# A change to a kernel

A Trainium2 kernel in raw Bass. Each change is traced through the code before it is run; then its result is given, and at the end why.

## The inputs

From the reference program:

~~~python
D_MODEL = 2048
BATCH = 1
SEQ = 512
DEPTH = 1
MEM_LEN = 256
A_HEADS = 6
A_HEAD_DIM = 128
A_KV_RANK = 256
IDX_HEADS = 16
IDX_DIM = 64
TOPK_MAX = 256
Q_BLOCK = 128
B_HEADS = 12
B_KV_HEADS = 2
B_HEAD_DIM = 64
WINDOW = 128
BAND_BLOCK = 128
C_HEADS = 4
C_HEAD_DIM = 128
NUM_BUCKETS = 32
MAX_DISTANCE = 128
EPS = 1e-6
A_WIDTH = A_HEADS * A_HEAD_DIM
B_WIDTH = B_HEADS * B_HEAD_DIM
B_KV_WIDTH = B_KV_HEADS * B_HEAD_DIM
C_WIDTH = C_HEADS * C_HEAD_DIM
N_BRANCH = 3
IN_SIZES = (A_WIDTH, A_KV_RANK, IDX_HEADS * IDX_DIM, IDX_DIM, IDX_HEADS, A_WIDTH,
            B_WIDTH, B_KV_WIDTH, B_KV_WIDTH, B_WIDTH,
            C_WIDTH, C_WIDTH,
            N_BRANCH * D_MODEL)
IN_COLS = sum(IN_SIZES)
HEAD_DIM = 64
MIX_WIDTH = D_MODEL
N_HEADS_A = (MIX_WIDTH // 2) // HEAD_DIM
N_HEADS_B = (MIX_WIDTH // 2) // HEAD_DIM
WIDTH_A = N_HEADS_A * HEAD_DIM
WIDTH_B = N_HEADS_B * HEAD_DIM
IN_WIDTH = 4 * WIDTH_A + 4 * WIDTH_B
T5_MAX_DISTANCE = 1024
GRID_W = 64
NA_ROWS = 8
def setup_inputs(seed=0):
    out = dict(first_inputs(seed))
    for name, value in second_inputs(seed + 1).items():
        if name != "x":
            out[name + "_2"] = value
    return out
def setup_inputs(seed=0):
    import zlib
    import numpy as np
    out = dict(_drawn_inputs(seed))
    spreads = {}
    factors = {'norm_g': 4.299,
     'kv_norm_g': 8.0,
     'idx_k_ln_g': 7.492,
     'idx_k_ln_b': 8.0,
     'q_norm_a': 8.0,
     'k_norm_a': 8.0,
     'q_norm_b': 8.0,
     'k_norm_b': 8.0,
     'sinks_b': 27.52,
     'mem_norm_g': 8.0,
     'q_norm_c': 8.0,
     'k_norm_c': 8.0,
     'gate_bias': 8.0,
     't5_bias_2': 7.757,
     'na_rpb_2': 6.154,
     'ln_bias_2': 2.842}
    for name, (base, spread) in spreads.items():
        noise = np.random.default_rng([zlib.crc32(name.encode()), seed]).standard_normal(out[name].shape)
        drawn = base * np.exp(spread * noise) if base else spread * noise
        out[name] = __import__('jax').numpy.asarray(drawn.astype(out[name].dtype))
    for name, factor in factors.items():
        out[name] = (out[name] * factor).astype(out[name].dtype)
    return out
~~~

## The kernel

This version passes the check below. Parts that the changes do not touch are left out, as marked.

~~~python
from contextlib import ExitStack
import numpy as np
import concourse.bass as bass
from concourse import mybir
F32 = mybir.dt.float32
F32R = mybir.dt.float32r
ACT = mybir.ActivationFunctionType
ALU = mybir.AluOpType
AX = mybir.AxisListType
P = 128
D, T, MEM = 2048, 512, 256
KT = D // P
# ... lines 13 to 37 left out
CON = {}
_at = 0
for _n, _w in (("ident", 128), ("ones", 128), ("aident", 128), ("heads", 78), ("pick", 6), ("nmask", 128)):
# ... lines 41 to 70 left out
def constants():
    con = np.zeros((P, N_CON), np.float32)
    eye = np.eye(P, dtype=np.float32)
    con[:, slice(*CON["ident"])] = eye
# ... lines 75 to 82 left out
    for half in range(2):
        pick[[32 * half, 64 + 32 * half], half] = 1.0
# ... lines 85 to 94 left out
def build_kernel(nc, wst, xt_in, mem_in, par_in, con_in, pos_in, tab1_in, tab2_in, rpb_in, lng_in, lnb_in, out):
# ... lines 96 to 111 left out
    with ctx:
# ... lines 113 to 117 left out
        def sb_at(name, shape, at, dt=F32):
            return nc.alloc_sbuf_tensor_at(name, shape, dt, offset=at)
        def sem(name):
            return ctx.enter_context(nc.semaphore(name))
        KB = 1024
        W_AT, RA, RB, Y = region(48 * KB), region(64 * KB), region(64 * KB), region(0)
# ... lines 124 to 126 left out
        act_a = [sb_at(f"act_a{i}", [P, KT, T], RA + 32 * KB * i, F32R) for i in range(2)]
# ... lines 128 to 136 left out
        sq_r = [sb_at(f"sq_r{i}", [P, 2 * T], RA + 32 * KB + 4 * KB * i) for i in range(4)]
        warm = sb_at("warm", [P, 256], RA + 44 * KB)
        row_sums = [sb_at(f"row_sums{i}", [P, 256], Y + 22 * KB + KB * i) for i in range(2)]
        raw_m = w_raw + [sb_at(f"raw_m{i}", [P, CK * GC], RA + 8 * KB * i) for i in range(2)]
        hi_m = w_hi + [sb_at(f"hi_m{i}", [P, CK * GC], RA + 16 * KB + 8 * KB * i, F32R) for i in range(2)]
        lo_m = w_lo + [sb_at(f"lo_m{i}", [P, CK * GC], RA + 48 * KB + 8 * KB * i, F32R) for i in range(2)]
# ... lines 143 to 158 left out
        v_nat = sb_at("v_nat", [P, TB, A_W], RB + 12 * KB)
        kt_c = sb_at("kt_c", [P, HEADS_C, MEM], RB + o + 20 * KB)
        sq_w = sb_at("sq_w", [P, 1024], RB + o + 28 * KB)
        score = sb_at("score", [P, TB, T], RB)
        qb1 = [sb_at(f"qb1{i}", [P, T], RB + 8 * KB + 2 * KB * i) for i in range(2)]
        kb1 = [sb_at(f"kb1{i}", [P, T], RB + 12 * KB + 2 * KB * i) for i in range(2)]
        vb1 = [sb_at(f"vb1{i}", [P, TB, P], RB + 16 * KB + 2 * KB * i) for i in range(2)]
        gb1 = [sb_at(f"gb1{i}", [P, T], RB + 20 * KB + 2 * KB * i) for i in range(2)]
        bb1 = [sb_at(f"bb1{i}", [P, 2 * ROW_B - P], RB + 24 * KB + 3 * KB * i) for i in range(2)]
        qkvg = [[sb_at(f"qkvg{i}{c}", [P, T], RA + 2 * KB * (4 * i + c)) for c in range(4)] for i in range(2)]
        b2 = [sb_at(f"b2_{i}", [P, 896], RA + (16, 56)[i // 2] * KB + 3584 * (i % 2)) for i in range(4)]
        nl = [sb_at(f"nl{i}", [P, 8, 64], RA + 24 * KB + 2 * KB * i) for i in range(2)]
        nb = [sb_at(f"nb{i}", [P, 4, 8, 32], (RA + 28 * KB if i < 2 else Y) + 4 * KB * (i % 2)) for i in range(4)]
# ... lines 172 to 177 stand in the diff
        ln_b = sb_at("ln_b", [P, D], RA + 40 * KB)
        w_hi_x = [sb_at("w_hi_x0", [P, CK * GC], RA + 48 * KB, F32R), sb_at("w_hi_x1", [P, CK * GC], Y, F32R)]
        w_lo_x = [sb_at("w_lo_x0", [P, CK * GC], RA + 56 * KB, F32R), sb_at("w_lo_x1", [P, CK * GC], Y + 8 * KB, F32R)]
        last_hi_w = [w_hi[0], w_hi_x[0], w_hi_x[1], w_hi[1]]
        last_lo_w = [w_lo[0], w_lo_x[0], w_lo_x[1], w_lo[1]]
        stage = [sb_at(f"stage{i}", [P, 2, T], Y + 4 * KB * i) for i in range(2)]
        prob = sb_at("prob", [P, 4, T], Y + 8 * KB)
        prob_t = [sb_at(f"prob_t{i}", [P, 4, P], Y + 16 * KB + 2 * KB * i) for i in range(2)]
        o_st = [sb_at(f"o_st{i}", [P, T], Y + 20 * KB + 2 * KB * i) for i in range(2)]
        rbc = sb_at("rbc", [P, T], Y + 16 * KB)
        rdiag = sb_at("rdiag", [P, TB, P], Y + 18 * KB)
        tr_h = [sb_at(f"tr_h{i}", [P, T], Y + 20 * KB + 2 * KB * i) for i in range(2)]
        sq_q = sb_at("sq_q", [P, 2, T], Y + 8 * KB)
# ... lines 191 to 238 left out
        ident = con[:, CON["ident"][0]:CON["ident"][1]]
        ones = con[:, CON["ones"][0]:CON["ones"][1]]
        aident = con[:, CON["aident"][0]:CON["aident"][1]]
        bank = [ctx.enter_context(nc.psum_tensor(f"bank{i}", [P, 512], F32)) for i in range(8)]
# ... lines 243 to 281 left out
        pv2_ready, o2_ready = sem("pv2_psum"), sem("o2_ready")
# ... lines 283 to 292 left out
        vt_psum, vt_ready, vw_ready = sem("v_tok_psum"), sem("v_tok_ready"), sem("v_windows")
# ... lines 294 to 355 left out
        def unit_of(step, cc):
            return 4 * step + (cc - 4)
        def evac_act(step, half):
            return 2 * step + (52 + half)
        def turns_done(kind, step, part):
            return step if kind == "A2" else 2 * step + (part - 9)
        def evac_dve(step, half):
            return 2 * step + (28 + half)
        PARTS_1 = ((0, 3), (3, 6), (6, 10), (10, 14), (14, 15), (15, 16))
        PARTS_2 = ((0, 4), (4, 8), (14, 15), (8, 10), (10, 14), (15, 16))
        Y_LOADS = (0, 1, 3, 4)
        def q_rows(att, dst, src):
            if att == "N2":
                return (dst.rearrange("p (b r c) -> p b r c", b=4, r=8),
                        src.rearrange("p (r b c) -> p b r c", b=4, r=8))
# ... lines 371 to 382 stand in the diff
            return 16 * step + (16 - 16 * par)
        KV_BANK = (0, 2)
        Q_BANK, T_BANK, O_BANK, V_BANK = (2, 3), (4, 5), 6, 7
        BAND0 = lambda k: 0 if tb_of(k) else P
        block = ctx.enter_context(nc.Block())
        @block.sync
        def _(sp):
            def weights(c):
                if c >= 4:
                    sp.wait_ge(lo_ready, c - 3 if c < 10 else c - 1)
                extra = c < 8 and c % 4 >= 2
                sp.dma_start((raw_m[c % 4] if c < 8 else w_raw[c % 2])[:], wst[c])\
                    .then_inc((wm_loaded if extra else w_loaded)[c % 2], 16)
# ... lines 396 to 460 left out
        def _(pe):
# ... lines 462 to 474 left out
            def mem_chunk(c, between=None):
                for kt in range(4):
# ... lines 477 to 482 left out
                    elif c < 4 or kt == 0:
# ... lines 484 to 528 left out
            for c in range(C_X, C_X + 4):
# ... lines 530 to 539 left out
                elif c == C_X + 1:
# ... lines 541 to 553 left out
            for kt in range(2):
                for b in range(TB):
                    last = pe.transpose(bank[4 + kt][:, b * P:(b + 1) * P], ckv_n[:, b, kt * P:(kt + 1) * P], ident)
# ... lines 557 to 560 left out
            for kind in range(2):
                chunk_ready(pe, C_KVUP + kind)
                for b in range(TB):
# ... lines 564 to 569 left out
                    for half in range(2):
                        for kt in range(2):
                            last = mm3(pe, bank[KV_BANK[u % 2] + half][:, 0:384], ckv_t[0][:, kt, b * P:(b + 1) * P],
                                       ckv_t[1][:, kt, b * P:(b + 1) * P], wt(w_hi[kind], kt, half * 384, 384, A_W),
                                       wt(w_lo[kind], kt, half * 384, 384, A_W), start=(kt == 0), stop=(kt == 1))
                    last.then_inc(chunk_used if b == TB - 1 else kv_psum, 1)
                if kind == 0:
                    for b in range(TB):
                        last = pe.transpose(bank[4][:, 80 * b:80 * b + 80], ik_f[:, b * P:(b + 1) * P], ident[0:80, 0:80])
                    last.then_inc(sp_t, 1)
            def turn_short_keys():
                pe.wait_ge(sp_c, 1)
                for b in range(TB):
                    last = pe.transpose(bank[6][:, b * P:(b + 1) * P], ik_d[:, b, :, :].rearrange("p a c -> p (a c)"), ident)
                last.then_inc(sp_t, 1)
                pe.wait_ge(sp_c, 2)
                for kv in range(2):
                    for b in range(TB):
                        last = pe.transpose(bank[4 + kv][:, b * P:(b + 1) * P],
                                            kb_n[:, b, kv, :, :].rearrange("p a c -> p (a c)"), ident)
                last.then_inc(sp_t, 1)
            def turn_keys(blocks):
                pe.wait_ge(sp_c, 3)
                for b in blocks:
                    pe.wait_ge(sp_o, 3 + max(b - 1, 0))
                    for h in range(HEADS_A):
                        bk = 4 + 2 * (b % 2) + h // 4
                        last = pe.transpose(bank[bk][:, (h % 4) * P:(h % 4 + 1) * P], k_nat[:, b, h * P:(h + 1) * P], ident)
# ... lines 598 to 605 left out
            def turn_mem_keys():
                pe.wait_ge(sp_c, 4)
                pe.wait_ge(sp_o, 6)
                for h in range(HEADS_C):
                    for b in range(2):
                        at = (h % 2) * 256 + b * P
                        last = pe.transpose(bank[4 + h // 2][:, at:at + P], mem_kn[:, b, h * P:(h + 1) * P], ident)
                last.then_inc(sp_t, 1)
            def ssq(i, s):
# ... lines 615 to 617 left out
                for half in range(2):
                    for n in range(2):
                        r = 64 * n + 32 * half
                        last = pe.matmul(bank[4][r:r + 32, 0:256], con[:, at:at + 32], sq_q[:, n, 256 * half:256 * half + 256],
                                         start=(j == 0), stop=(j == 7), skip_group_check=True)
                last.then_inc(qssq, 1)
            def turn_ssq():
                pe.wait_ge(qcp, 1)
                for b in range(2):
                    last = pe.transpose(bank[5][:, b * P:(b + 1) * P], ssq_rows[:, b * P:(b + 1) * P], ident)
# ... lines 628 to 663 left out
            def idx_units(t, par):
                pe.wait_ge(i_rel, 6 * t + 6)
                for j in range(3):
                    tb = 3 - j
                    for e in range(2):
                        half = slice(64 * e, 64 * e + 64)
                        pe.matmul(bank[2 + 3 * e + j][:, 0:P * (tb + 1)], qb1[par][half, tb * P:(tb + 1) * P],
                                  ik_t[half, 0:P * (tb + 1)], start=True, stop=True).then_inc(i_psum, 1)
# ... lines 672 to 688 left out
            def qk(kind, it, k, q, kk):
                u, tb = 4 * it + k, tb_of(k)
                if kind == "B":
# ... lines 692 to 694 left out
                    for e in range(2):
                        half = slice(64 * e, 64 * e + 64)
                        pe.matmul(bank[Q_BANK[e]][:, 256 * (k % 2) + c0:256 * (k % 2) + 256], q[half, tb * P:(tb + 1) * P],
                                  kk[half, (tb - 1) * P + c0:(tb + 1) * P], start=True, stop=True)\
                            .then_inc((half_done, s_ready)[e], 1)
                else:
                    pe.wait_ge(l_ready, u - 1 if k else u)
                    w = width_of(kind, k)
                    pe.matmul(bank[Q_BANK[k % 2]][:, 0:w], q[:, tb * P:(tb + 1) * P], kk[:, 0:w], start=True, stop=True)\
                        .then_inc(s_ready, 1)
            def turn(kind, it, k):
# ... lines 706 to 708 left out
                for b in blocks_of(kind, k):
                    last = pe.transpose(bank[T_BANK[k % 2]][:, b * P:(b + 1) * P], prob[:, k, b * P:(b + 1) * P], ident)
                last.then_inc(t_ready, 1)
            def pv(kind, it, k, v):
# ... lines 713 to 716 left out
                pt = prob_t[k % 2]
                if kind == "B":
                    for e_ in range(2):
                        bs = [b for b in blocks_of(kind, k) if b // 2 == e_]
                        for b in bs:
                            last = pe.matmul(bank[O_BANK][64 * e_:64 * e_ + 64, tb * P:(tb + 1) * P],
                                             v[:, tb - 1 + b % 2, 64:128], pt[:, b, :], start=(b == bs[0]), stop=(b == bs[-1]))
                else:
                    bs = blocks_of(kind, k)
                    for b in bs:
                        last = pe.matmul(bank[O_BANK][:, tb * P:(tb + 1) * P], v[:, b, :], pt[:, b, :],
# ... lines 728 to 730 left out
            def att1_part(kind, it, hs, par):
# ... lines 732 to 735 left out
                elif hs == 1:
# ... lines 737 to 741 left out
                elif kind == "B":
# ... lines 743 to 747 left out
                elif hs == 2:
# ... lines 749 to 803 left out
                    rows_t(pe, c, range(6), act_a, (2 * s, 2 * s + 1))
                    if c == 1 and last_tiles:
                        pe.wait_ge(up_hi, 8)
                        pe.wait_ge(up_lo, 9)
                    rows_t(pe, c, range(6, 8), act_a, (2 * s, 2 * s + 1)).then_inc(chunk_used, 1)
            pe.wait_ge(up_ev, 26)
            pe.wait_ge(up_hi, 7)
            pe.wait_ge(up_lo, 8)
            for s in range(2):
                wo_group(0, s, last_tiles=(s == 0))
            with pe.Fori(1, 4) as i:
                for s in range(2):
                    wo_group(i, s)
# ... lines 817 to 823 stand in the diff
                    if kind == "A2":
                        tb = tb_of(cc)
# ... lines 826 to 832 stand in the diff
                slot, off = at2(kind, cc)
                for e in range(2):
                    pe.wait_ge(p2_ready, 2 * u + (e + 1))
                    for b in range(n):
                        c = slice(off + b * P, off + (b + 1) * P)
                        last = pe.transpose(turn_bank(kind, cc, e)[:, c], prob[:, 2 * slot + e, c], ident)
                    last.then_inc(t2_ready, 1)
            def pv2(kind, step, cc, par):
                u, n = unit_of(step, cc), 4 if kind == "A2" else 2
                c = tb_of(cc) if kind == "A2" else cc
                pe.wait_ge(pt2_dve, u + 1)
                pe.wait_ge(pt2_act, u + 1)
                if cc == 0:
                    if not (isinstance(step, int) and step == 1):
                        pe.wait_ge(o2_ready, step - 1)
                if cc == 0 or (cc == 2 and kind != "A2"):
                    pe.wait_ge(vt_ready, turns_done(kind, step, cc // 2))
                for b in range(n):
                    for e in range(2):
                        vb = b if kind == "A2" else 2 * cc + b
                        last = pe.matmul(bank[O_BANK][64 * e:64 * e + 64, c * P:(c + 1) * P],
                                         v_tok[par][:, vb, 64 * e:64 * e + 64], turned_to(kind, cc, e)[:, at2(kind, cc)[1] // P + b, :],
                                         start=(b == 0), stop=(b == n - 1), skip_group_check=True)
                if cc == 3:
                    last.then_inc(pv2_ready, 1)
            def v_turn(kind, step, par, part):
                if part == 0 and kind == "A2":
                    pe.wait_ge(ev_dve, evac_dve(step - 1, 1))
                    if not (isinstance(step, int) and step == 1):
                        pe.wait_ge(vt_ready, step - 1)
# ... lines 863 to 874 stand in the diff
            pe.wait_ge(x1l_s, 7)
            def all_turned(u):
                pe.wait_ge(pt2_dve, u)
                pe.wait_ge(pt2_act, u)
            def beat(before, step, cc, par):
                if cc % 2 == 0:
                    if cc == 0:
                        pe.wait_ge(ev_act, evac_act(step - 1, 0))
                        pe.wait_ge(ev_dve, evac_dve(step - 1, 0))
                    if cc or before:
                        all_turned(unit_of(step, cc))
                    for c in (cc, cc + 1):
                        qk2("A2", step, c, par)
                    if cc:
                        for c in (0, 1):
                            pv2("A2", step, c, par)
                    elif before:
                        for c in (2, 3):
                            pv2(before, step - 1, c, 1 - par)
                else:
                    for c in (cc - 1, cc):
                        turn2("A2", step, c)
                    if cc == 1:
                        v_turn("A2", step, par, 0)
            def merged_burst(before, step, half, par):
# ... lines 900 to 923 stand in the diff
                    return
# ... lines 925 to 943 stand in the diff
                    return
                if cc >= 2 and kind:
                    pv2(kind, step, cc - 2, par)
                elif cc < 2 and before:
                    pv2(before, step - 1, cc + 2, 1 - par)
                if cc >= 1 and kind:
                    turn2(kind, step, cc - 1)
                elif cc == 0 and before:
                    turn2(before, step - 1, 3)
                if kind and cc == 1:
                    v_turn(kind, step, par, 0)
                if kind == "N2" and cc == 2:
                    v_turn(kind, step, par, 1)
# ... lines 957 to 976 left out
            pair_step(9, 0, "M2", "A2")
            with pe.Fori(0, 3) as i:
                pair_step(2 * i + 10, 1, "M2", "M2")
                pair_step(2 * i + 11, 0, "M2", "M2")
# ... lines 981 to 997 left out
            burst("N2", "M2", 16, 0, 1)
            pe.wait_ge(ev_act, evac_act(15, 1))
            pe.wait_ge(ev_dve, evac_dve(15, 1))
            for cc in range(1, 5):
# ... lines 1002 to 1004 left out
                if cc < 4:
                    burst("N2", "M2", 16, cc, 1)
            for cc in range(2):
                burst(None, "N2", 17, cc, 0)
            pe.drain().then_inc(barrier, 1)
            pe.wait_ge(l2_ready, 128)
            def out_group(n_out, s):
                if n_out == 1:
                    pe.wait_ge(o2_ready, 16)
# ... lines 1014 to 1016 left out
                if n_out:
                    pe.wait_ge(x1_scaled, n_out)
                    for b in range(TB):
                        for n in range(4):
                            pe.matmul(bank[4 * s + b][:, n * P:(n + 1) * P], xw[s][:, n, b * P:(b + 1) * P], ident,
# ... lines 1022 to 1037 left out
            for b in range(TB):
# ... lines 1039 to 1041 left out
                for n in range(4):
                    pe.matmul(dst[:, n * P:(n + 1) * P], xw[1][:, n, b * P:(b + 1) * P], ident,
# ... lines 1044 to 1055 left out
        def _(act):
            for first, n in ((e_ready, 8), (pt_act, 4), (i_rel, 6), (x1h_s, 2), (ev_act, 3)):
                act.sem_inc(first, n)
            def copy(dst, src, **kw):
                return act.activation(dst, src, ACT.Copy, **kw)
# ... lines 1061 to 1075 left out
            def square(q):
                if q >= 4:
                    act.wait_ge(x_s[q - 4], 16)
                    src = x_raw[:, 2 * (q - 4):2 * (q - 4) + 2, :]
                else:
                    src = mem_raw[:, 2 * q:2 * q + 2, :]
                if q >= 4:
                    act.wait_ge(sq_used, q - 3)
                act.activation(sq_r[q % 4][:], src.rearrange("p a b -> p (a b)"), ACT.Square).then_inc(sq_s, 1)
            def mem_out(kv):
                act.wait_ge(chunk_used, 4 * kv + 4)
                act.wait_ge(rs_s, 2)
                dst = (mem_kn, mem_vn)[kv]
                act.activation(dst[:, 1, :], bank[2 * kv + 1][:], ACT.Identity, scale=rstd[:, 2:3]).then_inc(ev_act, 1)
# ... lines 1090 to 1244 left out
            def turned_act(kind, it, k):
                act.wait_ge(t_ready, 4 * it + k + 1)
                if kind == "B" and not tb_of(k):
                    for b in (1, 3):
                        last = copy(prob_t[1][:, b, :], bank[T_BANK[1]][:, b * P:(b + 1) * P])
                else:
                    n = len(blocks_of(kind, k))
                    last = copy(prob_t[1][:, 0:n, :], bank[T_BANK[1]][:, 0:n * P].rearrange("p (a b) -> p a b", b=P))
                last.then_inc(pt_act, 1)
            def att_act(kind, it, hs, sink):
# ... lines 1255 to 1257 left out
                elif kind == "B":
# ... lines 1259 to 1262 left out
                    elif hs == 3:
                        turned_act(kind, it, 3)
                elif hs == 1:
# ... lines 1266 to 1268 left out
                elif hs == 2:
# ... lines 1270 to 1274 left out
            def mix_item(kind, it0, i, par, last=False):
                it = 2 * i + (it0 + par)
                g = 2 * i + (G_MIX + 6 + it0 + par)
                for hs in range(4):
# ... lines 1279 to 1283 left out
                    elif hs == 2:
# ... lines 1285 to 1314 left out
                    copy(act_b[0][:, bass.ds(4 * i + 2 * s, 2), :], stage[s][:]).then_inc(x1h_s, 1)
            def exp2(kind, step, cc):
                u, w = unit_of(step, cc), 512 if kind == "A2" else 256
                slot, off = at2(kind, cc)
                for e in range(2):
                    pr = prob[:, 2 * slot + e, off:off + w]
                    act.wait_ge(m2_ready, 2 * u + (e + 1))
                    act.activation(pr, pr, ACT.Exp, bias=nmx[:, cc, e:e + 1], accum_out=rs[:, cc, e:e + 1]).then_inc(e2_ready, 1)
            def turned2_act(kind, step, cc):
                n = 2 if kind == "N2" else 4
                act.wait_ge(t2_ready, 2 * unit_of(step, cc) + 2)
                copy(turned_to(kind, cc, 1)[:, 0:n, :],
                     turn_bank(kind, cc, 1)[:, 0:n * P].rearrange("p (a b) -> p a b", b=P))\
                    .then_inc(pt2_act, 2 if kind == "M2" else 1)
# ... lines 1329 to 1335 stand in the diff
            def y_hi(p):
                k0, k1 = PARTS_2[p]
                act.wait_ge(y_loaded[Y_LOADS.index(p)], 32)
                copy(act_b[0][:, k0:k1, :], o_raw[:, k0:k1, :]).then_inc(oh_s, 1)
            def burst_act(kind, before, step, cc, par):
                if kind == "A2":
                    for c in (cc, cc + 1) if cc % 2 == 0 else (cc - 1, cc):
                        (turned2_act if cc % 2 else exp2)(kind, step, c)
                    if cc == 1:
# ... lines 1345 to 1365 stand in the diff
                if kind == "N2" and cc == 2:
                    v_turned(kind, step, par, 1)
            def pair_step(step, par, kind, before, new, final=False):
                for cc in range(4):
                    g = 2 * step + (G_IN2 + cc // 2)
                    if kind:
                        split_hi(act, 2 * g + (cc % 2 + 1), 1 - cc % 2)
                    burst_act(kind, before, step, cc, par)
                    if new:
                        if not kind:
                            split_hi(act, 2 * g + (cc % 2 + 1), 1 - cc % 2)
                        if cc == 1:
                            summed(g)
                            dst, src = q_rows(new, qkvg[1 - par][0][:], bank[0][:])
                            copy(dst, src, scale=HD2 ** -0.5).then_inc(ev_act, 1)
                        elif cc == 3:
# ... lines 1382 to 1393 left out
            pair_step(8, 1, "A2", "A2", "N2")
            pair_step(9, 0, "M2", "A2", "N2")
            with act.Fori(0, 2) as i:
                pair_step(2 * i + 10, 1, "M2", "M2", "N2")
                pair_step(2 * i + 11, 0, "M2", "M2", "N2")
            pair_step(14, 1, "M2", "M2", "N2")
            pair_step(15, 0, "M2", "M2", "N2", final=True)
            split_hi(act, 2 * G_OUT2 + 1, 1)
            for cc in range(4):
                burst_act("N2", "M2", 16, cc, 1)
# ... lines 1404 to 1406 left out
            burst_act(None, "N2", 17, 0, 0)
# ... lines 1408 to 1434 left out
        def _(dve):
# ... lines 1436 to 1438 left out
            def scaled(dst, src, by):
                return dve.tensor_scalar(dst, src, by, None, ALU.mult)
# ... lines 1441 to 1452 left out
            def mem_out(kv):
                dve.wait_ge(chunk_used, 4 * kv + 4)
                dve.wait_ge(rs_s, 2)
                scaled((mem_kn, mem_vn)[kv][:, 0, :], bank[2 * kv][:], rstd[:, 0:1]).then_inc(ev_dve, 1)
# ... lines 1457 to 1497 left out
            for b in range(TB):
                last = scaled(rdiag[:, b, :], ident, rsk[:, 2 * b:2 * b + 1])
# ... lines 1500 to 1527 left out
            def link(ins):
                n_sp[0] += 1
                ins.then_inc(sp_v, 1)
# ... lines 1531 to 1544 left out
            def sum_sq(src, heads, dim, c0=0):
                sq = sq_w[:, 0:heads * dim].rearrange("p (h d) -> p h d", d=dim)
                link(dve.tensor_tensor(sq, src, src, ALU.mult))
# ... lines 1548 to 1613 left out
            for b in range(TB):
                for kv in range(2):
                    for e in range(2):
                        last = scaled(kb_n[:, b, kv, e, :], bkv_n[:, b, 64 * kv:64 * kv + 64], rsk[:, 2 * b + kv:2 * b + kv + 1])
# ... lines 1618 to 1635 left out
            for kv in range(2):
                last = scaled(kt_b[:, kv, :], bank[4 + kv][:], pcol("k_b"))
# ... lines 1638 to 1732 left out
            def soft_a(kind, it, k, rqc=None, par=0, nsink=None):
                u, tb = 4 * it + k, tb_of(k)
                w, dst, src = width_of(kind, k), prob[:, k, :], bank[Q_BANK[k % 2]]
# ... lines 1736 to 1741 left out
                if kind == "B":
                    c0 = BAND0(k)
                    for e in range(2):
                        c, cb = slice(256 * e + c0, 256 * e + 256), slice(ROW_B * e + c0, ROW_B * e + 256)
                        sc = slice(256 * (k % 2) + c0, 256 * (k % 2) + 256)
                        last = dve.scalar_tensor_tensor(out=dst[:, c], in0=bank[Q_BANK[e]][:, sc], scalar=rqc(tb, e), in1=bb1[par][:, cb],
# ... lines 1748 to 1755 left out
                if kind == "A":
                    dve.scalar_tensor_tensor(out=dst[:, 0:w], in0=src[:, 0:w], scalar=rqc(tb, 0),
# ... lines 1758 to 1762 left out
                else:
                    dve.tensor_scalar(dst[:, 0:w], src[:, 0:w], rqc(tb, 0), -3.4e38, ALU.mult, ALU.max,
# ... lines 1765 to 1784 left out
            def turned_dve(kind, it, k):
                dve.wait_ge(t_ready, 4 * it + k + 1)
                n = len(blocks_of(kind, k))
                dve.tensor_copy(prob_t[0][:, 0:n, :], bank[T_BANK[0]][:, 0:n * P].rearrange("p (a b) -> p a b", b=P))\
                    .then_inc(pt_dve, 1)
            def att_dve(kind, it, hs, split, **kw):
                if kind == "B":
                    if hs < 2:
                        soft_a(kind, it, 2 * hs, **kw)
                        soft_a(kind, it, 2 * hs + 1, **kw)
                        (split, lambda: turned_dve(kind, it, 0))[hs]()
                        soft_b(kind, it, 2 * hs)
                        soft_b(kind, it, 2 * hs + 1)
                    elif hs == 3:
                        turned_dve(kind, it, 2)
                elif hs == 0:
# ... lines 1801 to 1804 left out
                elif hs == 1:
# ... lines 1806 to 1810 left out
                elif hs == 2:
                    turned_dve(kind, it, 2)
            for kind, it0, n in (("B", 2, ITEMS_B), ("C", 8, ITEMS_C), ("A", 12, ITEMS_A)):
# ... lines 1814 to 1827 left out
                with dve.Fori(0, n // 2) as i:
                    for par in range(2):
# ... lines 1830 to 1838 left out
                        for hs in range(4):
# ... lines 1840 to 1842 left out
                            elif hs == 2:
                                split_lo(dve, 2 * g + 2, 0)
                            elif hs == 3 and kind == "B":
# ... lines 1846 to 1852 left out
                        dve.scalar_tensor_tensor(out=o_st[par][:], in0=bank[O_BANK][:], scalar=0.5, in1=gb1[par][:],
# ... lines 1854 to 1908 left out
            def soft2_a(kind, step, cc, par):
                u = unit_of(step, cc)
                slot, off = at2(kind, cc)
                for e in range(2):
                    dst, src = prob[:, 2 * slot + e, :], logit_bank(kind, cc, e)
                    dve.wait_ge(s2_ready, 2 * u + (e + 1 if kind != "M2" else 4 if not off else 2))
                    dve.nop(nofuse=True)
                    if kind == "A2":
                        tb = tb_of(cc)
                        ins = dve.tensor_tensor_reduce(out=dst, in0=src[:], in1=b2[2 * par + e][:, 384 - P * tb:896 - P * tb],
                                                       scale=1.0, scalar=-3.4e38, op0=ALU.add, op1=ALU.max,
                                                       accum_out=mx[:, cc, e:e + 1])
                    else:
                        ins = dve.tensor_tensor_reduce(out=dst[:, off:off + 256], in0=src[:, off:off + 256],
                                                       in1=nb[2 * par + e][:, cc, :, :].rearrange("p a b -> p (a b)"),
                                                       scale=1.0, scalar=-3.4e38, op0=ALU.add, op1=ALU.max,
                                                       accum_out=mx[:, cc, e:e + 1])
                    ins.then_inc(l2_ready, 1)
                for e in range(2):
                    dve.wait_ge(l2_ready, 2 * u + (e + 1))
                    scaled(nmx[:, cc, e:e + 1], mx[:, cc, e:e + 1], -1.0).then_inc(m2_ready, 1)
            def soft2_b(kind, step, cc):
                u, w = unit_of(step, cc), 512 if kind == "A2" else 256
                slot, off = at2(kind, cc)
                for e in range(2):
                    pr = prob[:, 2 * slot + e, off:off + w]
                    dve.wait_ge(e2_ready, 2 * u + (e + 1))
                    dve.reciprocal(rden[:, cc, e:e + 1], rs[:, cc, e:e + 1]).then_inc(v2a, 1)
                    dve.wait_ge(v2a, 2 * u + (e + 1))
                    scaled(pr, pr, rden[:, cc, e:e + 1]).then_inc(p2_ready, 1)
            def turned2_dve(kind, step, cc):
                n = 2 if kind == "N2" else 4
                dve.wait_ge(t2_ready, 2 * unit_of(step, cc) + 2)
                dve.tensor_copy(turned_to(kind, cc, 0)[:, 0:n, :],
                                turn_bank(kind, cc, 0)[:, 0:n * P].rearrange("p (a b) -> p a b", b=P))\
                    .then_inc(pt2_dve, 2 if kind == "M2" else 1)
            def gated2(kind, step, par):
                dve.wait_ge(pv2_ready, step)
                dve.wait_ge(y_out[par], y_count(step, par))
                if kind == "A2":
                    last = dve.scalar_tensor_tensor(out=o_st[par][:], in0=bank[O_BANK][:], scalar=0.5,
                                                    in1=qkvg[par][3][:], op0=ALU.mult, op1=ALU.mult)
                else:
                    for cb in range(4):
                        ov, gv = (t[:].rearrange("p (r c) -> p r c", c=64)[:, :, 16 * cb:16 * cb + 16]
                                  for t in (o_st[par], qkvg[par][3]))
                        last = dve.scalar_tensor_tensor(
                            out=ov, in0=bank[O_BANK][:, P * cb:P * cb + P].rearrange("p (r c) -> p r c", c=16),
                            scalar=0.5, in1=gv, op0=ALU.mult, op1=ALU.mult)
                last.then_inc(o2_ready, 1)
            def last_lo(k, par, n):
                dve.wait_ge(oh_s, len(PARTS_1) + n)
# ... lines 1961 to 1982 stand in the diff
                        dve.wait_ge(b2_loaded[par], bias2_count(step, par))
                    for c in (cc, cc + 1):
                        soft2_a("A2", step, c, par)
                    split()
                    for c in (cc, cc + 1):
                        soft2_b("A2", step, c)
                else:
                    if cc == 1 and before:
                        gated2(before, step - 1, 1 - par)
                    for c in (cc - 1, cc):
                        turned2_dve("A2", step, c)
                    split()
            def burst_dve(kind, before, step, cc, par):
                if kind:
                    if cc == 0:
                        dve.wait_ge(nb_ready, 2 * step - 16)
# ... lines 1999 to 2005 stand in the diff
                if kind:
                    soft2_b(kind, step, cc)
            def pair_step(step, par, kind, before, new, final=False):
                for cc in range(4):
                    g = 2 * step + (G_IN2 + cc // 2)
                    split = lambda: split_lo(dve, 2 * g + (cc % 2 + 1), 1 - cc % 2)
                    if kind == "M2":
                        merged_dve(before, step, cc, par, split)
                    elif kind:
                        beat_dve(before, step, cc, par, split)
                    if new:
                        if not kind:
                            split()
# ... lines 2019 to 2021 left out
                        elif cc == 3:
# ... lines 2023 to 2025 left out
                            if new == "N2" and not (isinstance(step, int) and step < 10):
# ... lines 2027 to 2029 left out
                            if kind == "M2":
                                dve.wait_ge(o2_ready, step - 1)
# ... lines 2032 to 2038 left out
            pair_step(8, 1, "A2", "A2", "N2")
            pair_step(9, 0, "M2", "A2", "N2")
            with dve.Fori(0, 2) as i:
                pair_step(2 * i + 10, 1, "M2", "M2", "N2")
                pair_step(2 * i + 11, 0, "M2", "M2", "N2")
            pair_step(14, 1, "M2", "M2", "N2")
            pair_step(15, 0, "M2", "M2", "N2", final=True)
            burst_dve("N2", "M2", 16, 0, 1)
            split_lo(dve, 2 * G_OUT2 + 1, 1)
            burst_dve("N2", "M2", 16, 1, 1)
            part_lo(PARTS_2, 1, len(PARTS_1))
            last_lo(14, 0, 3)
            for cc in range(2, 4):
                burst_dve("N2", "M2", 16, cc, 1)
            part_lo(PARTS_2, 3, len(PARTS_1))
            for cc in range(2):
                burst_dve(None, "N2", 17, cc, 0)
# ... lines 2056 to 2101 left out
        def _(pool):
# ... lines 2103 to 2110 left out
            def bias_rows(dst, src):
                pool.dma_start(dst.ap(), src.unsqueeze(1).to_broadcast(list(dst.shape))).then_inc(brow_out, 16)
# ... lines 2113 to 2221 left out
            def load_part(src, parts, p):
                k0, k1 = parts[p]
                pool.dma_start(o_raw[:, k0:k1, :], src[k0:k1].rearrange("n p t -> p n t")).then_inc(ol_s[p], 16)
# ... lines 2225 to 2292 left out
            def y_store(step, par):
                pool.wait_ge(o2_ready, step)
                pool.nop(nofuse=True)
                pool.dma_start(y_d[step - 1], o_st[par][:]).then_inc(y_out[par], 16)
            def pair_step(step, par, kind, before, following):
                if kind == "N2":
                    windows(step, par)
                if following:
# ... lines 2301 to 2303 left out
                    if following == "N2" and not (isinstance(step, int) and step < 9):
# ... lines 2305 to 2307 left out
                    if following == "N2":
# ... lines 2309 to 2317 left out
            pair_step(8, 1, "A2", "A2", "N2")
            pair_step(9, 0, "N2", "A2", "N2")
            with pool.Fori(0, 3) as i:
                pair_step(2 * i + 10, 1, "N2", "N2", "N2")
                pair_step(2 * i + 11, 0, "N2", "N2", "N2")
# ... lines 2323 to 2388 left out
~~~

## The check

Each version is built for the chip and then run in the instruction-level simulator with its race detector on. The run must end, and the outputs must be finite and agree with the reference within bounds. A version can fail by a data race, a semaphore race, a deadlock, NaN or inf, wrong values, a read of memory that it has not written, or a refusal by the build. The simulator fills memory that was never written with NaN and refuses most reads of bytes that still belong to an earlier tile.

## Change 1, to the kernel above

~~~diff
--- before.py
+++ after.py
@@ -172,6 +172,7 @@
         v_tok = [sb_at(f"v_tok{i}", [P, 8, P], RA + 36 * KB + 4 * KB * i) for i in range(2)]
         v_win = [sb_at(f"v_win{i}", [P, 1024], RA + 48 * KB + 4 * KB * i) for i in range(2)]
         prob_t_b = [sb_at(f"prob_t_b{i}", [P, 4, P], RA + 52 * KB + 2 * KB * i) for i in range(2)]
+        prob_t_c = [sb_at(f"prob_t_c{i}", [P, 4, P], RA + 56 * KB + 2 * KB * i) for i in range(2)]
         th_2 = sb_at("th_2", [P, 2, T], RA + 44 * KB)
         z = sb_at("z", [P, TB, D], RA)
         ln_g = sb_at("ln_g", [P, D], RA + 32 * KB)
@@ -371,12 +372,16 @@
             return dst, src
         def at2(kind, cc):
             return (cc // 2, 256 * (cc % 2)) if kind == "M2" else (cc % 2, 0)
+        def bank_pair(kind, cc):
+            return {"A2": cc % 2, "M2": cc // 2, "N2": 0}[kind]
         def logit_bank(kind, cc, e):
-            return bank[2 * (cc % 2) + 2 + e] if kind == "A2" else bank[Q_BANK[e]]
+            return bank[2 * bank_pair(kind, cc) + 2 + e]
         def turn_bank(kind, cc, e):
-            return bank[2 * (cc % 2) + 2 + e] if kind == "A2" else bank[T_BANK[e]]
+            return bank[T_BANK[e]] if kind == "N2" else bank[2 * bank_pair(kind, cc) + 2 + e]
         def turned_to(kind, cc, e):
-            return (prob_t_b if kind == "A2" and cc % 2 else prob_t)[e]
+            return ((prob_t, prob_t_c if kind == "M2" else prob_t_b)[bank_pair(kind, cc)])[e]
+        def v_turn_bank(kind, part):
+            return bank[O_BANK if kind == "M2" and part else V_BANK]
         def y_count(step, par):
             return 8 * step + (8 - 8 * par)
         def bias2_count(step, par):
@@ -817,7 +822,7 @@
             def qk2(kind, step, cc, par):
                 u, q, kk = unit_of(step, cc), qkvg[par][0], qkvg[par][1]
                 off = at2(kind, cc)[1]
-                if kind != "A2" and not off:
+                if kind == "N2":
                     pe.wait_ge(l2_ready, 2 * u)
                 for e in range(2):
                     half = slice(64 * e, 64 * e + 64)
@@ -826,7 +831,7 @@
                         ins = pe.matmul(logit_bank(kind, cc, e)[:], q[half, tb * P:(tb + 1) * P], kk[half, :], start=True, stop=True)
                     else:
                         kv = kk[half, :].rearrange("p (r c) -> p r c", c=64)[:, :, BLK_START[cc]:BLK_START[cc] + 32]
-                        ins = pe.matmul(bank[Q_BANK[e]][:, off:off + 256], q[half, cc * P:(cc + 1) * P], kv, start=True, stop=True)
+                        ins = pe.matmul(logit_bank(kind, cc, e)[:, off:off + 256], q[half, cc * P:(cc + 1) * P], kv, start=True, stop=True)
                     ins.then_inc(s2_ready, 1)
             def turn2(kind, step, cc):
                 u, n = unit_of(step, cc), 4 if kind == "A2" else 2
@@ -863,12 +868,14 @@
                 elif part == 0:
                     pe.wait_ge(vw_ready, step - 8)
                     pe.wait_ge(vt_ready, turns_done(kind, step, 0) - 1)
+                elif kind == "M2":
+                    pe.wait_ge(o2_ready, step - 1)
                 else:
                     pe.wait_ge(vt_ready, turns_done(kind, step, 0))
                 for x in range(4):
                     src = qkvg[par][2][:, x * P:(x + 1) * P] if kind == "A2" else \
                         v_win[par][:, (4 * part + x) * P:(4 * part + x + 1) * P]
-                    last = pe.transpose(bank[V_BANK][:, x * P:(x + 1) * P], src, ident)
+                    last = pe.transpose(v_turn_bank(kind, part)[:, x * P:(x + 1) * P], src, ident)
                 last.then_inc(vt_psum, 1)
             pe.wait_ge(x1f_s, 18)
             pe.wait_ge(x1h_s, 9)
@@ -900,24 +907,16 @@
                 if half == 0:
                     pe.wait_ge(ev_act, evac_act(step - 1, 0))
                     pe.wait_ge(ev_dve, evac_dve(step - 1, 0))
-                    if before == "A2":
-                        all_turned(unit_of(step, 0))
-                two = (2 * half, 2 * half + 1)
-                for cc in two:
-                    qk2("M2", step, cc, par)
-                if before == "M2":
-                    for cc in two:
+                    all_turned(unit_of(step, 0))
+                    for cc in range(4):
+                        qk2("M2", step, cc, par)
+                    for cc in range(4) if before == "M2" else (2, 3):
                         pv2(before, step - 1, cc, 1 - par)
-                elif half == 0:
-                    for cc in (2, 3):
-                        pv2(before, step - 1, cc, 1 - par)
-                if half:
-                    for cc in (0, 1):
+                else:
+                    for cc in range(4):
                         turn2("M2", step, cc)
-                    v_turn("M2", step, par, 1)
-                elif before == "M2":
-                    for cc in (2, 3):
-                        turn2(before, step - 1, cc)
+                    for part in range(2):
+                        v_turn("M2", step, par, part)
             def burst(kind, before, step, cc, par):
                 if kind == "A2":
                     beat(before, step, cc, par)
@@ -925,19 +924,16 @@
                 if kind == "M2":
                     if cc % 2 == 0:
                         merged_burst(before, step, cc // 2, par)
-                    elif cc == 1:
-                        v_turn(kind, step, par, 0)
                     return
                 if kind:
                     if cc == 0:
                         pe.wait_ge(ev_act, evac_act(step - 1, 0))
                         pe.wait_ge(ev_dve, evac_dve(step - 1, 0))
+                        all_turned(unit_of(step, 0))
                     qk2(kind, step, cc, par)
                 if before == "M2" and cc < 2:
                     for c in (2 * cc, 2 * cc + 1):
                         pv2(before, step - 1, c, 1 - par)
-                    for c in (2, 3) if cc == 0 else ():
-                        turn2(before, step - 1, c)
                     if cc == 1:
                         turn2(kind, step, 0)
                         v_turn(kind, step, par, 0)
@@ -1329,7 +1325,7 @@
             def v_turned(kind, step, par, part):
                 act.wait_ge(vt_psum, turns_done(kind, step, part))
                 copy(v_tok[par][:, 4 * part:4 * part + 4, :],
-                     bank[V_BANK][:].rearrange("p (a b) -> p a b", b=P)).then_inc(vt_ready, 1)
+                     v_turn_bank(kind, part)[:].rearrange("p (a b) -> p a b", b=P)).then_inc(vt_ready, 1)
             def last_hi(k, par):
                 act.wait_ge(o2_ready, k + 1)
                 copy(act_b[0][:, k, :], o_st[par][:]).then_inc(oh_s, 1)
@@ -1345,21 +1341,20 @@
                         v_turned(kind, step, par, 0)
                     return
                 if kind == "M2":
-                    if cc % 2 == 0:
-                        for c in (cc, cc + 1):
+                    if cc == 0:
+                        for c in range(4):
                             exp2(kind, step, c)
-                        if cc:
-                            turned2_act(kind, step, 1)
-                        elif before == "M2":
-                            turned2_act(before, step - 1, 3)
-                    if cc in (1, 2):
-                        v_turned(kind, step, par, cc - 1)
+                    elif cc == 2:
+                        for c in (1, 3):
+                            turned2_act(kind, step, c)
+                        for part in range(2):
+                            v_turned(kind, step, par, part)
                     return
                 if kind:
                     exp2(kind, step, cc)
                 if cc >= 1 and kind:
                     turned2_act(kind, step, cc - 1)
-                elif cc == 0 and before:
+                elif cc == 0 and before == "N2":
                     turned2_act(before, step - 1, 3)
                 if kind and cc == 1:
                     v_turned(kind, step, par, 0)
@@ -1961,22 +1956,19 @@
                 dve.tensor_tensor(act_b[1][:, k, :], o_st[par][:], act_b[0][:, k, :].bitcast(F32), ALU.subtract)\
                     .then_inc(olo_s, 1)
             def merged_dve(before, step, cc, par, split):
-                if cc % 2:
-                    split()
-                    return
                 if cc == 0:
                     dve.wait_ge(nb_ready, 2 * step - 16)
-                for c in (cc, cc + 1):
-                    soft2_a("M2", step, c, par)
-                if cc:
-                    turned2_dve("M2", step, 1)
-                elif before == "M2":
-                    turned2_dve(before, step - 1, 3)
+                    for c in range(4):
+                        soft2_a("M2", step, c, par)
+                elif cc == 1:
+                    gated2(before, step - 1, 1 - par)
+                elif cc == 2:
+                    for c in (1, 3):
+                        turned2_dve("M2", step, c)
                 split()
-                for c in (cc, cc + 1):
-                    soft2_b("M2", step, c)
-                if cc:
-                    gated2(before, step - 1, 1 - par)
+                if cc == 0:
+                    for c in range(4):
+                        soft2_b("M2", step, c)
             def beat_dve(before, step, cc, par, split):
                 if cc % 2 == 0:
                     if cc == 0:
@@ -1999,7 +1991,7 @@
                     soft2_a(kind, step, cc, par)
                 if cc >= 1 and kind:
                     turned2_dve(kind, step, cc - 1)
-                elif cc == 0 and before:
+                elif cc == 0 and before == "N2":
                     turned2_dve(before, step - 1, 3)
                 if cc == 1 and before:
                     gated2(before, step - 1, 1 - par)
~~~

### Trace

1. Hunks in order.
   - SBUF: new `prob_t_c[0..1]` at RA+56 KB and RA+58 KB, 2 KB each.
   - Helpers: `bank_pair`. M2 logits and turned blocks both go to banks 2,3 (cc 0,1) and 4,5 (cc 2,3). `turned_to` picks `prob_t` or `prob_t_c`. `v_turn_bank` is bank 6 for M2 part 1, otherwise bank 7.
   - `qk2`: the `l2_ready` wait stays for N2 only.
   - `v_turn`: M2 part 1 waits `o2_ready, step - 1` in place of `vt_ready`.
   - PE `merged_burst`: half 0 has `all_turned`, four `qk2` and all old `pv2`; half 1 has four `turn2` and both `v_turn`.
   - PE `burst`: `v_turn` at cc 1 is gone for M2, `all_turned` is added for N2, and the late `turn2` is gone.
   - ACT: `v_turned` reads `v_turn_bank`; four `exp2` at cc 0; turned copies 1 and 3 and both `v_turned` at cc 2.
   - DVE: four `soft2_a` and four `soft2_b` at cc 0, `gated2` at cc 1, turned copies at cc 2. Carry-over of M2 into N2 is removed.

2. `prob_t_c` bytes. It covers RA+56 to 60 KB. `b2[2]` starts at RA+56 KB and `b2[3]` 3584 bytes later; both serve A2 with par 1, last at step 8. The DVE reads them in `soft2_a`, and the first `prob_t_c` write follows `t2_ready` of step 9, which descends from later DVE work. `w_lo_x[0]` also lies there, for the output projection; the lines that first fill it are left out. Readers come after their writers: `turned2_*` writes under `turned_to("M2", 3, e)`, and `pv2` reads the same name.

3. Can logits and turned blocks collide in one bank? For step 9 the units are 32 to 35. `soft2_a` with cc 0 waits for `s2_ready` at 2·32+4 = 68, so both matmul pairs into banks 2,3 have ended; cc 1 waits 2·33+2 = 68. cc 2 waits 72, for banks 4,5. `turn2` waits for `p2_ready`, incremented in `soft2_b`, which follows four `soft2_a` whose ends the DVE has waited for through `l2_ready`. Thus every logit read is over before PE writes a turned block there.

4. Does the next step's `qk2` overwrite turned blocks before they are copied? The first `merged_burst` line after the evacuation waits is `all_turned(unit_of(step, 0))`. At step 10 it needs 36 on both counters. Step 9 adds 2 at c=1 and 2 at c=3 on each engine, 32 to 36. The removed `l2_ready` wait is covered by this, and step 16 has the same line, needing 60.

5. Deadlock around the moved `gated2`? At step 10, PE half 0 issues `pv2("M2", 9, 0..3)`, and the last raises `pv2_ready` to 9. The DVE at cc 1 waits for 9 and raises `o2_ready` to 9. PE half 1 waits `o2_ready` 9 before its part 1 transpose into bank 6. Nothing in that chain depends on PE's later work. At step 9 the previous kind is A2, and `pv2` for (2, 3) finishes it; `o2_ready` 8 follows. No cycle appears in the printed lines.

6. Bank 7: part 0 at step 10 waits `vt_ready` at turns_done − 1 = 2·10−9−1 = 10, so both copies of step 9 are over. No conflict there.

7. Bank 6 now has a second use. Write: `pe.transpose(v_turn_bank(kind, part)...)` at step 9, half 1. Read: ACT's `v_turned("M2", 9, 0, 1)` copies bank 6 into `v_tok`, then increments `vt_ready` to 10. Next write: `pv2("M2", 9, 0, 0)` in step 10, half 0. Is that write held until the copy ends?
   - `pv2` with cc 0 waits `vt_ready, turns_done(kind, step, cc // 2)`: 2·9+0−9 = 9. Part 0's copy alone gives 9.
   - Its `o2_ready` wait is for 8, the gating of step 8, before the transpose.
   - `pt2_act` 33 comes from `turned2_act`, which ACT issues ahead of both `v_turned` calls.
   - The wait for 10 stands only in `pv2` with cc 2, after cc 0 and cc 1 have written columns 0 to 255 of bank 6.

8. Do the other waits on PE's way to that `pv2` carry the order? `ev_act, evac_act(step - 1, 0)` needs 2·9+52 = 70, the half 0 evacuation. ACT issues that at cc 1 of step 9 (`elif cc == 3` being the second half), before `v_turned` at cc 2. `ev_dve` and `pt2_dve` come from the DVE, whose cc 1 and cc 2 work waits for nothing ACT does after its part 1 copy. The four `qk2` before `pv2` carry no printed wait for M2.

9. Weights: ACT calls `split_hi` before `burst_act` in each cc when there is a kind, so the chunk split at cc 2 precedes the copy. The chunk split at cc 3 would follow it, but appears to be consumed at cc 0 of the next step. PE's `pair_step` body is left out, so the place of that chunk relative to `burst` is not printed. The tail shows the pattern: `burst("N2", "M2", 16, 0, 1)` comes first, then `pe.wait_ge(ev_act, evac_act(15, 1))`, which is the first printed wait that would imply the copy. Inside that burst, `pv2("M2", 15, 0)` waits `vt_ready` 21, whereas part 1's copy gives 22.

10. Consequence: PE writes bank 6 on all partitions while nothing printed orders it after ACT's read of the same bank. The Trainium skill's PSUM page says TensorE writing against a ScalarE read in one bank and quadrant is a collision that hardware does not arbitrate. Before the change every value turn used bank 7 and `pv2` bank 6, so waiting for part 0 alone sufficed.

11. Remaining places. `v_tok` keeps its parity and part offsets. `prob` for step 10 is rewritten after the DVE has waited on `t2_ready` of step 9's units. `prob_t` is rewritten after transposes that PE issues behind `pv2`, and that page says matmuls complete in program order. N2's turned banks 4,5 are free by `all_turned`.

12. Weighing. Deadlock, stale reads and the new SBUF bytes find no support in the printed lines. The unclosed point is bank 6: the part 1 copy against the next step's first `pv2`, from step 10 on. A happens-before detector would flag it even if projection time normally separates the accesses. The doubt left is a hidden PE wait. The forecast is a data race in PSUM.

Verdict before the run: it fails with a data race (chance of passing: 22 in 100).

### Result

The version failed with a data race.

~~~text
PsumBankConflict: PSUM bank conflict (core 0): PE WRITE(bank6) and the earlier Activation READ(bank6) both use PSUM bank 6, partitions 0-31, and nothing orders them: the earlier instruction is Activation instruction #722 and engine PE is only synchronized with Activation instructions through #721.
Prior Instruction I-10221 : ACT Activation wait:S[v_tok_psum]>=10 out=[dt.float32@v_tok0_129_set+512:[[1024, 128], [1, 512]]] in=[dt.float32@bank6_set:[[512, 128], [1, 512]], 0, 1, 0] func=ActivationFunctionType.Copy  update:S[v_tok_ready]++1
Current Instruction I-6957 :  PE Matmult wait:S[v_tok_ready]>=R[PE_tmp_6954] out=[dt.float32@bank6_set:[[512, 64], [1, 128]]] in=[dt.float32@prob_t0_148_set:[[512, 128], [1, 128]], dt.float32@v_tok0_129_set:[[1024, 128], [1, 64]]] start_tensor_calc=True stop_tensor_calc=False tile_size=(128, 64) tile_position=(0, 0) 
~~~

## Trying a fix

Steps 7 and 8 found this. The earlier ACT copy reads bank 6 after v_tok_psum 10; the PE matmul is pv2("M2", 9, 0, 0), whose vt_ready wait counts 9. Activation #722 is that copy, and #721 is the last instruction covered. The first pv2 must wait for 10.

~~~diff
--- before.py
+++ after.py
@@ -852,5 +852,5 @@
                         pe.wait_ge(o2_ready, step - 1)
                 if cc == 0 or (cc == 2 and kind != "A2"):
-                    pe.wait_ge(vt_ready, turns_done(kind, step, cc // 2))
+                    pe.wait_ge(vt_ready, turns_done(kind, step, 1 if kind == "M2" else cc // 2))
                 for b in range(n):
                     for e in range(2):
~~~

Every M2 step's first pv2 now waits for both copies: 10 for step 9, 22 for step 15. ACT issues them at cc 2 of the same step, fed by earlier PE work, so no cycle appears. N2 keeps part 0, since its part 1 is turned later. The remaining risk is a hidden fault: prob_t_c shares RA+56 KB with w_lo_x[0], whose first fill is left out, and the window reloads are left out too. Chance of passing: 80 in 100.

The patched version passed the check.

The run confirms that the copy and the matmul in bank 6 are now ordered, and no second fault showed; it was not run on a chip. The patch cures the fault. It gives up the overlap of the part 1 copy with the matmuls of cc 0 and cc 1, which shared bank 6 forbids anyway. The forecast's risks over `w_lo_x[0]` and the window reloads rested on left-out lines; the check reported nothing there.

## Why change 1 failed

The message reports two accesses to bank 6 with nothing to order them, and the Trainium skill's PSUM page gives the rule: a TensorE write against a ScalarE read in one bank and quadrant is not arbitrated, and colliding reads can return wrong data. In the original kernel every value turn used bank 7, so a wait for part 0 alone was safe. A chip's results could be wrong whenever the two overlap, or if PE writes before the copy has read.

The trace in hindsight. The forecast was right. Steps 7 and 8 decided it, and they hold.

Step 9 rested on left-out lines, the PE `pair_step` body, and guessed that the cc 3 chunk "appears to be consumed at cc 0 of the next step". The result settles the doubt that mattered: no unseen PE wait orders the copy before the write. The patched version passed the check, so the checker found no fault in the points closed in steps 2 to 6 and 11.

To carry over. When a PSUM bank gains a second use, take each access to it, read or write, and check that it is ordered after the other use's earlier accesses by other engines in the same quadrants; a semaphore count that sufficed with separate banks can be one short.
